# A change to a kernel

A Trainium2 kernel in Tile for eight cores. Each change is traced through the code before it is run; then its result is given, and at the end why.

## The inputs

From the reference program:

~~~python
D_MODEL = 2048
BATCH = 1
SEQ = 256
DEPTH = 1
GRID_W = 64
CTX_LEN = 256
EPS = 1e-6
MLA_HEADS = 8
MLA_NOPE = 128
MLA_ROPE = 64
MLA_V = 128
MLA_Q_RANK = 512
MLA_KV_RANK = 512
MLA_SCALE = (MLA_NOPE + MLA_ROPE) ** -0.5
ROPE_BASE = 10000.0
NA_HEADS = 4
NA_HEAD_DIM = 128
NA_KH = 8
NA_KW = 16
NA_SCALE = NA_HEAD_DIM ** -0.5
FN_GROUPS = 4
FN_CH = 128
MLA_WIDTH = MLA_HEADS * MLA_V
NA_WIDTH = NA_HEADS * NA_HEAD_DIM
FN_WIDTH = FN_GROUPS * FN_CH
MIX_WIDTH = MLA_WIDTH + NA_WIDTH + FN_WIDTH
IN_SPLITS = (MLA_Q_RANK, MLA_KV_RANK, MLA_ROPE, NA_WIDTH, NA_WIDTH, NA_WIDTH, FN_WIDTH)
IN_COLS = sum(IN_SPLITS)
D_FF = 5632
CONV_W = 3
Q_BLOCK = 128
kernel_name = 'hybrid_mla_natten_fnet_convffn_prefix'
_drawn_inputs = setup_float32
def setup_float32(seed: int = 0) -> dict:
    key = jax.random.key(0)
    ks = jax.random.split(key, 24)
    D = D_MODEL
    def nrm(k, shape, scale):
        return jax.random.normal(k, shape, jnp.float32) * scale
    return {
        'x': nrm(ks[0], (BATCH, SEQ, D), 1.0),
        'c': nrm(ks[1], (BATCH, D), 1.0),
        'ctx': nrm(ks[2], (BATCH, CTX_LEN, D), 1.0),
        'c_ctx': nrm(ks[3], (D,), 1.0),
        'w_mod': nrm(ks[4], (DEPTH, D, 6 * D), D ** -0.5),
        'b_mod': nrm(ks[5], (DEPTH, 6 * D), 0.02),
        'g_attn': 1.0 + nrm(ks[6], (DEPTH, D), 0.02),
        'g_ffn': 1.0 + nrm(ks[7], (DEPTH, D), 0.02),
        'w_in': nrm(ks[8], (DEPTH, D, IN_COLS), D ** -0.5),
        'g_q': 1.0 + nrm(ks[9], (DEPTH, MLA_Q_RANK), 0.02),
        'w_uq': nrm(ks[10], (DEPTH, MLA_Q_RANK, MLA_HEADS * (MLA_NOPE + MLA_ROPE)), MLA_Q_RANK ** -0.5),
        'g_kv': 1.0 + nrm(ks[11], (DEPTH, MLA_KV_RANK), 0.02),
        'w_ukv': nrm(ks[12], (DEPTH, MLA_KV_RANK, MLA_HEADS * (MLA_NOPE + MLA_V)), MLA_KV_RANK ** -0.5),
        'na_rpb': nrm(ks[13], (DEPTH, NA_HEADS, 2 * NA_KH - 1, 2 * NA_KW - 1), 0.1),
        'w_fnet': nrm(ks[14], (DEPTH, FN_GROUPS, FN_CH, FN_CH), FN_CH ** -0.5),
        'w_out': nrm(ks[15], (DEPTH, MIX_WIDTH, D), MIX_WIDTH ** -0.5),
        'w_up': nrm(ks[16], (DEPTH, D, 2 * D_FF), D ** -0.5),
        'conv_w': nrm(ks[17], (DEPTH, CONV_W, 2 * D_FF), CONV_W ** -0.5),
        'conv_b': nrm(ks[18], (DEPTH, 2 * D_FF), 0.02),
        'w_down': nrm(ks[19], (DEPTH, D_FF, D), D_FF ** -0.5),
        'g_final': 1.0 + nrm(ks[20], (D,), 0.02),
    }
def setup_float32(seed=0):
    import zlib
    import numpy as np
    out = dict(_drawn_inputs(seed))
    spreads = {}
    factors = {'g_attn': 8.0,
     'g_ffn': 3.832,
     'g_q': 8.0,
     'g_kv': 8.0,
     'na_rpb': 8.0,
     'conv_b': 4.87,
     'g_final': 2.891}
    for name, (base, spread) in spreads.items():
        noise = np.random.default_rng([zlib.crc32(name.encode()), seed]).standard_normal(out[name].shape)
        drawn = base * np.exp(spread * noise) if base else spread * noise
        out[name] = __import__('jax').numpy.asarray(drawn.astype(out[name].dtype))
    for name, factor in factors.items():
        out[name] = (out[name] * factor).astype(out[name].dtype)
    return out
def setup_inputs():
    return {k: jnp.asarray(v).astype(jnp.bfloat16) for k, v in setup_float32(0).items()}
~~~

## The kernel

This version passes the check below. Parts that the changes do not touch are left out, as marked.

~~~python
import math
import numpy as np
import ml_dtypes
import concourse.bass as bass
from concourse import mybir
from concourse.libnrt import PhysicalAddress, get_dma_mask_from_physical, logical_to_physical_core_id
BF = mybir.dt.bfloat16
F32 = mybir.dt.float32
HF = mybir.dt.float16
U16 = mybir.dt.uint16
ACT = mybir.ActivationFunctionType
OP = mybir.AluOpType
AX = mybir.AxisListType
EPS = 1e-6
MLA_SCALE = (128 + 64) ** -0.5
NA_SCALE = 128 ** -0.5
CORES = ("core_a", "core_b", "hbm")
GROUPS = [list(range(8))]
NEG = -1e30
def input_shard_spec():
    return {
        "x": (None, None, CORES),
        "ctx": (None, None, CORES),
        "w_out": (None, None, CORES),
        "w_down": (None, None, CORES),
        "w_uq": (None, None, CORES),
        "w_ukv": (None, None, CORES),
    }
def _constants():
# ... lines 30 to 36 left out
    J = np.zeros((128, 128))
# ... lines 38 to 43 left out
    C = (np.cos(a2) * s).reshape(2, 128, 2, 128)
    S = (-np.sin(a2) * s).reshape(2, 128, 2, 128)
# ... lines 46 to 60 left out
def kernel(tc, ins, outs):
# ... lines 62 to 68 left out
    V, A, T, G, SP = nc.vector, nc.scalar, nc.tensor, nc.gpsimd, nc.sync
    sync_dep = mybir.DependencyInfo(mybir.DependencyClass.Sync, mybir.DependencyReason.DATA)
    with tc.sbuf_pool(name="ov", bufs=1) as ov, tc.sbuf_pool(name="wt", bufs=1) as wp, tc.sbuf_pool(name="sb", bufs=1) as sb, \
            tc.psum_pool(name="ps", bufs=8) as pp, \
            tc.manual_schedule(engines={mybir.EngineType.PE, mybir.EngineType.DVE, mybir.EngineType.Activation, mybir.EngineType.SP, mybir.EngineType.Pool}):
        def psum(dt=F32):
            return pp.tile([128, 512 if dt == F32 else 1024], dt, tag="bank", name="bank")
        def st(shape, dt, name):
            return sb.tile(shape, dt, name=name)
        stream = []
        def wdma(out_ap, in_ap, after=None, ahead=1150000):
            d = SP.dma_start(out=out_ap, in_=in_ap)
            if after is not None:
                tc.add_manual_dep(d.ins, after.ins.name, sync_dep, reason="exchange first")
            run = in_ap.shape[-1] * 2
            size = 2 * math.prod(in_ap.shape) * (1 if run >= 512 else 2)
            total = 0
            for prev, n in reversed(stream):
                total += n
                if total >= ahead:
                    tc.add_manual_dep(d.ins, prev.ins.name, sync_dep, reason="stream depth")
                    break
            stream.append((d, size))
            return d
        dummy = st([128, 1], F32, "dummy")
        V.memset(dummy[:], 0.0)
        def preload(func, in_ap):
            A.activation(out=dummy[0:in_ap.shape[0], :], in_=in_ap, func=func, scale=0.0)
        pid = SP.partition_id()
        head = pid // 2
        half = pid % 2
        preload(ACT.Silu, dummy[:])
        xc = ov.tile([128, 4, 256], BF, name="xc", offset=72 * 1024)
        A.dma_start(out=xc[:, 0:2, :], in_=ins["x"][0].rearrange("(t p) c -> p t c", p=128))
        A.dma_start(out=xc[:, 2:4, :], in_=ins["ctx"][0].rearrange("(t p) c -> p t c", p=128))
        cc_raw = st([128, 2, 16], BF, "cc_raw")
        A.dma_start(out=cc_raw[:, 0, :], in_=ins["c"][0].rearrange("(p k) -> p k", p=128))
        A.dma_start(out=cc_raw[:, 1, :], in_=ins["c_ctx"].rearrange("(p k) -> p k", p=128))
        big = st([128, 576], BF, "big")
        G.dma_start(out=big[:], in_=t_big[:, :])
        og = ov.tile([128, 8, 256], HF, name="og", offset=0)
        nfg = ov.tile([128, 2, 8, 128], HF, name="nfg", offset=4 * 1024)
        cg = ov.tile([128, 8, 512], HF, name="cg", offset=8 * 1024)
        cst = st([128, 8, 4], F32, "cst")
        sst = st([128, 8, 4], F32, "sst")
        hT = ov.tile([128, 2, 8, 512], HF, name="hT", offset=16 * 1024 + 256)
        krT = st([64, 8, 64], HF, "krT")
        xg = st([128, 8, 520], U16, "xg")
        kvbA = ov.tile([128, 2, 512], HF, name="kvbA", offset=46 * 1024 + 256)
        kvbB = ov.tile([128, 2, 256], HF, name="kvbB", offset=48 * 1024 + 256)
        def open_block(bufs, n):
            cm = tc.collective(replica_groups=GROUPS, shared_outs=bufs, sems=n)
            return cm, cm.__enter__()
        def bcast(cc, i, dst, src, repeat):
            cc.remote_dma_broadcast_einops(dst, src, remote_sem=cc.sems[i], repeat=repeat)
            cc.wait_inc(cc.sems[i], 16, acquire=[dst])
        blk1, cc1 = open_block([og[:], nfg[:], cg[:], cst[:], sst[:], hT[:], krT[:], xg[:], kvbA[:], kvbB[:]], 12)
        prm = st([112, 128], BF, "prm")
        G.dma_start(out=prm[0:96, :], in_=ins["b_mod"][0].rearrange("(k p) -> k p", p=128))
        G.dma_start(out=prm[96:112, :], in_=ins["g_attn"][0].rearrange("(k p) -> k p", p=128))
        prm3 = st([96, 128], BF, "prm3")
        V.memset(prm3[:], 0.0)
        G.dma_start(out=prm3[0:4, :], in_=ins["g_q"][0].rearrange("(k p) -> k p", p=128))
        G.dma_start(out=prm3[4:8, :], in_=ins["g_kv"][0].rearrange("(k p) -> k p", p=128))
        G.dma_start(out=prm3[8:24, :], in_=ins["g_ffn"][0].rearrange("(k p) -> k p", p=128))
        G.dma_start(out=prm3[32:92, 0:31], in_=ins["na_rpb"][0].rearrange("h a b -> (h a) b"))
        ropek = st([64, 2, 64], F32, "ropek")
        ident, cosc, sinc = big[:, 0:128], big[:, 128:256], big[:, 256:384]
        maskc, J = big[:, 384:448], big[:, 448:576]
        vpid = V.partition_id()
        vhalf = vpid % 2
        tpid = T.partition_id()
        wm = ins["w_mod"][0].rearrange("(p k) (ch c) -> p k ch c", p=128, ch=6)
        wmod = {}
        for ch in (0, 1):
            wmod[ch] = ov.tile([128, 16, 256], BF, name=f"wmod{ch}", offset=(56 + 8 * ch) * 1024)
        for ch in (2, 4, 3, 5):
            wmod[ch] = wp.tile([128, 16, 256], BF, name=f"wmod{ch}", tag="wmodl", bufs=3)
        def ld_mod(ch, after=None):
            for kh in range(2):
                wdma(wmod[ch][:, kh * 8:kh * 8 + 8], wm[:, kh * 8:kh * 8 + 8, ch, bass.ds(pid * 256, 256)], after=after)
        ld_mod(1)
        ld_mod(0)
        wi = ins["w_in"][0].rearrange("(k p) c -> p k c", p=128)
        def w_in_tile(name, off, col, n=128):
            w = ov.tile([128, 16, n], BF, name=name, offset=off)
            def half_load(kh, after=None):
                wdma(w[:, kh * 8:kh * 8 + 8, :], wi[:, kh * 8:kh * 8 + 8, col], after=after)
            return w, half_load
        w_low, ld_low = w_in_tile("w_low", 32 * 1024 + 256, bass.ds(pid * 128, 128))
        w_a, ld_a = w_in_tile("w_a", 36 * 1024 + 256, bass.ds(head * 128 + half * 512 + 1600, 128))
        w_b, ld_b = w_in_tile("w_b", 42 * 1024 + 256, bass.ds(head * 128 + half * 1536 + 1088, 128))
        w_kr = ov.tile([128, 16, 64], BF, name="w_kr", offset=40 * 1024 + 256)
        ld_low(0)
        ld_low(1)
        SP.dma_start(out=ropek[:].rearrange("p a b -> p (a b)"), in_=t_own[bass.ds(pid * 64, 64), :])
        sqd = ov.tile([128, 4, 256], BF, name="sqd", offset=78 * 1024)
        ssp = st([128, 4], F32, "ssp")
        for tt in (0, 1):
            V.scalar_tensor_tensor(out=sqd[:, tt], in0=xc[:, tt], scalar=1.0, in1=xc[:, tt], op0=OP.mult, op1=OP.mult,
                                   accum_out=ssp[:, tt:tt + 1])
        for tt in (2, 3):
            A.activation(out=sqd[:, tt], in_=xc[:, tt], func=ACT.Square, accum_out=ssp[:, tt:tt + 1])
        cs = st([128, 16, 2], HF, "cs")
        A.activation(out=cs[:].rearrange("p k v -> p v k"), in_=cc_raw[:], func=ACT.Silu)
        preload(ACT.Sqrt, ssp[:, 2:3])
        identh = st([128, 128], HF, "identh")
        V.tensor_copy(identh[:], ident)
        identf = st([128, 128], F32, "identf")
        V.tensor_copy(identf[:], ident)
# ... lines 179 to 185 left out
        V.memset(epsb[:], EPS)
        def rsqrt_mean(dst, ss, n, shape, name):
            sq_ = st(shape, F32, name + "_sq")
            A.activation(out=sq_[:], in_=ss, func=ACT.Sqrt, bias=epsb[0:shape[0], :], scale=1.0 / n)
            V.reciprocal(out=dst, in_=sq_[:])
        bcast(cc1, 0, sst[:], ssp[:], "R p f -> S p R f")
        w_uq = wp.tile([128, 4, 192], BF, name="w_uq")
        w_ukv = wp.tile([128, 4, 256], BF, name="w_ukv")
        rope = st([128, 2, 2, 64], F32, "rope")
        def mod_cols(p, chs):
            for ch in chs:
                for t in range(2):
                    i = (ch * 2 + t) * 2
                    for k in range(16):
                        T.matmul(p[:, i:i + 2], lhsT=wmod[ch][:, k, t * 128:t * 128 + 128], rhs=cs[:, k, :],
                                 start=k == 0, stop=k == 15)
# ... lines 202 to 205 left out
        def mod0(kh):
            for t in range(2):
                for k in range(kh * 8, kh * 8 + 8):
                    T.matmul(pm0[t][:, 0:2], lhsT=wmod[0][:, k, t * 128:t * 128 + 128], rhs=cs[:, k, :], start=k == 0, stop=k == 15)
        ss0 = st([128, 4], F32, "ss0")
        V.tensor_reduce(out=ss0[:], in_=sst[:].rearrange("p s t -> p t s"), axis=AX.X, op=OP.add)
        rs0 = st([128, 4], F32, "rs0")
        rsqrt_mean(rs0[:], ss0[:], 2048, [128, 4], "rs0")
# ... lines 214 to 219 left out
        xn = ov.tile([128, 4, 256], HF, name="xn", offset=74 * 1024)
        for tt in range(4):
# ... lines 222 to 232 left out
        V.tensor_tensor(out=m1[:, 1], in0=pm1[:, 4:8].rearrange("p (t v) -> p t v", t=2),
                        in1=bown[:, 1, :].unsqueeze(2).to_broadcast([128, 2, 2]), op=OP.add)
        V.scalar_tensor_tensor(out=A1[:], in0=m1[:, 1], scalar=1.0, in1=gao[:].unsqueeze(2).to_broadcast([128, 2, 2]),
                               op0=OP.add, op1=OP.mult)
        mod0(1)
        pxr = psum(BF)
# ... lines 239 to 242 left out
        for t in range(2):
            V.tensor_scalar(out=m1[:, 0, t], in0=pm0[t][:, 0:2], scalar1=bown[:, 0, t:t + 1], scalar2=None, op0=OP.add)
        hown = ov.tile([128, 2, 512], HF, name="hown", offset=76 * 1024)
        for t in range(2):
            hi = V.tensor_scalar(out=hown[:, t, 0:256], in0=pxt[0][:, t * 256:t * 256 + 256], scalar1=A1[:, t, 0:1],
                                 scalar2=m1[:, 0, t, 0:1], op0=OP.mult, op1=OP.add)
            A.activation(out=hown[:, t, 256:512], in_=pxt[1][:, t * 256:t * 256 + 256], func=ACT.Identity,
                         scale=A1[:, t, 1:2], bias=m1[:, 0, t, 1:2])
            bcast(cc1, 1 + t, hT[:, t], hown[:, t], "R p f -> S p R f")
        A.copy(out=xsT[:].rearrange("p t c -> p (t c)"), in_=pxr[:, 0:512])
        def h_all(k):
            return hT[:, k % 2, k // 2, :]
        def h_x(k):
            return hT[:, k % 2, k // 2, 0:256]
        KS = list(range(0, 16, 2)) + list(range(1, 16, 2))
        def proj(out_, w, rhs):
            for k in KS:
                T.matmul(out_, lhsT=w[:, k, :], rhs=rhs(k), start=k == KS[0], stop=k == KS[-1])
        wdma(w_kr[:], wi[:, :, 1024:1088], after=hi)
        ld_a(0)
        ld_a(1)
# ... lines 264 to 266 left out
        rpbT = st([31, 5], BF, "rpbT")
        V.tensor_copy(rpbT[:], prmT3[0:31, bass.ds((vpid // 2) * 15 + 38 - vhalf * 2, 5)])
        gown = st([128, 1], F32, "gown")
        V.tensor_copy(gown[:], prmT3[:, bass.ds(vpid, 1)])
        gfo = st([128, 2], F32, "gfo")
        V.tensor_copy(gfo[:], prmT3[:, bass.ds(vpid * 2 + 8, 2)])
        pb = psum()
        pbv = pb[:, 0:320].rearrange("p (k i) -> p k i", i=5)
        def na_bias(lo, hi_):
            for kc in range(lo, hi_):
                T.matmul(pbv[0:64, kc, :], lhsT=J[0:31, 63 - kc:127 - kc], rhs=rpbT[:], start=True, stop=True)
        na_bias(0, 32)
        pw = psum()
        for _ in range(6):
            T.matmul(pw[:], lhsT=ident, rhs=big[:, 0:512], start=True, stop=True)
        pl = [psum(), psum()]
        for k in KS:
            for v in range(2):
                T.matmul(pl[v][:, 0:256], lhsT=w_low[:, k, :], rhs=h_all(k)[:, v * 256:v * 256 + 256], start=k == KS[0], stop=k == KS[-1])
        low = st([128, 512], HF, "low")
        lst = st([128, 4], F32, "lst")
        lowi = V.tensor_scalar(out=low[:, 0:256], in0=pl[0][:, 0:256], scalar1=gown[:], scalar2=None, op0=OP.mult)
        A.mul(out=low[:, 256:512], in_=pl[1][:, 0:256], mul=gown[:])
        lowsq = st([128, 512], HF, "lowsq")
# ... lines 291 to 293 left out
        def rope_nat(dst, pv, tab, t1, t2):
            V.tensor_tensor(out=t1, in0=pv, in1=tab[0], op=OP.mult)
            sv, rv, tv = [z.rearrange("p t (a b c) -> p t a b c", a=2, b=2) for z in (pv, tab[1], t2)]
            for b in range(2):
                V.tensor_tensor(out=tv[:, :, :, b, :], in0=sv[:, :, :, 1 - b, :], in1=rv[:, :, :, b, :], op=OP.mult)
            V.tensor_tensor(out=dst, in0=t1, in1=t2, op=OP.add)
        pkr = psum()
        for k in KS:
            T.matmul(pkr[0:64, 0:64], lhsT=hT[:, k % 2, k // 2, bass.ds(tpid * 64, 64)], rhs=w_kr[:, k, :],
                     start=k == KS[0], stop=k == KS[-1])
        na_bias(32, 64)
        nab = st([128, 4, 64], BF, "nab")
        pst = psum()
        for tt in range(4):
            T.matmul(pst[:, tt:tt + 1], lhsT=lowsq[:, tt * 128:tt * 128 + 128], rhs=onesh[:, 0:1], start=True, stop=True)
        V.tensor_copy(lst[:], pst[:, 0:4])
        bcast(cc1, 9, cst[:], lst[:], "R p f -> S p R f")
        krn = st([64, 64], HF, "krn")
        kt1 = st([64, 2, 64], F32, "kt1")
        rope_nat(krn[:].unsqueeze(1), pkr[0:64, 0:64].unsqueeze(1), (ropek[:, 0:1, :], ropek[:, 1:2, :]), kt1[:, 0:1, :], kt1[:, 1:2, :])
        for rl_ in range(2):
            V.tensor_tensor(out=nab[rl_ * 64:rl_ * 64 + 64], in0=pbv[0:64, :, 1 - rl_:5 - rl_].rearrange("p k i -> p i k"),
                            in1=maskc[0:64].unsqueeze(1).to_broadcast([64, 4, 64]), op=OP.add)
        w_fn = st([128, 128], BF, "w_fn")
        dft = st([128, 2, 2, 128], BF, "dft")
        wdma(w_ukv[:], ins["w_ukv"][0].rearrange("(k p) c -> p k c", p=128), after=lowi)
        wdma(w_uq[:], ins["w_uq"][0].rearrange("(k p) c -> p k c", p=128))
        wdma(rope[:].rearrange("p a b c -> p (a b c)"), t_rope[:, :])
        ld_b(0)
        ld_b(1)
        wdma(w_fn[:], ins["w_fnet"][0].rearrange("g c d -> (g c) d")[bass.ds(head * 128, 128), :])
        wdma(dft[:].rearrange("p a b c -> p (a b c)"), t_dft.rearrange("h p f -> (h p) f")[bass.ds(half * 128, 128), :])
        w_out = ov.tile([128, 16, 256], BF, name="w_out", offset=101 * 1024)
        wo = ins["w_out"][0].rearrange("(k p) c -> p k c", p=128)
        ld_mod(2)
        for kh in range(2):
            wdma(w_out[:, kh * 8:kh * 8 + 8], wo[:, kh * 8:kh * 8 + 8])
        ld_mod(4)
        ld_mod(3)
        prm2 = st([88, 64], BF, "prm2")
        for r0, src in ((0, ins["conv_w"][0]), (66, ins["conv_b"])):
            n = src.shape[0]
            for g in range(2):
                for v in range(n):
                    SP.dma_start(out=prm2[r0 + v * 22 + g * 11:r0 + v * 22 + g * 11 + 11, :],
                                 in_=src[v, bass.ds(pid * 704 + g * 5632, 704)].rearrange("(k p) -> k p", p=64))
        wu = ins["w_up"][0].rearrange("(k p) c -> p k c", p=128)
        w_up = ov.tile([128, 16, 1408], BF, name="w_up", offset=56 * 1024)
        def ld_up(gv, c0, cn, n, after=None):
            for kh in range(n):
                ks = slice(kh * 16 // n, (kh + 1) * 16 // n)
                wdma(w_up[:, ks, gv * 704 + c0:gv * 704 + c0 + cn],
                     wu[:, ks, bass.ds(pid * 704 + gv * 5632 + c0, cn)], after=after)
        ld_up(0, 0, 256, 2)
        def pair_send(i, buf):
            counts = set()
            for arm in tc.SwitchCoreId([mybir.EngineType.Pool]):
                r = arm.logical % 8
                to = logical_to_physical_core_id(arm.logical - r + (r ^ 1), arm.node_id_4, trn_type="TRN2")
                pa = PhysicalAddress.from_phys(to, node_id=arm.node_id_4)
                mask = get_dma_mask_from_physical(int(arm) % 128, to)
                counts.add(bin(mask).count("1"))
                ap = buf[:, r % 2, :]
                cc1.remote_dma(ap, ap, remote_sem=cc1.sems[i], pid=pa.pnc, routing_id=pa.rid, dma_engine_mask=mask)
            (n,) = counts
            cc1.wait_inc(cc1.sems[i], n, acquire=[buf[:]])
        pa = psum()
        for k in KS[:4]:
            T.matmul(pa[:], lhsT=w_a[:, k, :], rhs=h_all(k), start=k == KS[0], stop=False)
        p = psum(HF)
        T.transpose(p[0:64, 0:64], krn[:], identh[0:64, 0:64])
        krm = st([64, 64], HF, "krm")
        V.tensor_copy(krm[:], p[0:64, 0:64])
        bcast(cc1, 4, krT[:], krm[:], "R p f -> S p R f")
        for k in KS[4:]:
            T.matmul(pa[:], lhsT=w_a[:, k, :], rhs=h_all(k), start=False, stop=k == KS[-1])
        V.tensor_copy(kvbA[:, bass.ds(vhalf, 1), :], pa[:].unsqueeze(1))
        pair_send(10, kvbA)
        krTf = krT[:].rearrange("p r f -> p (r f)")
        na_kT, vT, fT = kvbA[:, 0, :], kvbA[:, 1, :], kvbB[:, 1, :]
        ssq = st([128, 6], F32, "ssq")
        V.tensor_reduce(out=ssq[:, 0:2], in_=cst[:, 0:4, 0:2].rearrange("p s t -> p t s"), axis=AX.X, op=OP.add)
        V.tensor_reduce(out=ssq[:, 2:6], in_=cst[:, 4:8, :].rearrange("p s t -> p t s"), axis=AX.X, op=OP.add)
        rqk = st([128, 6], F32, "rqk")
        rsqrt_mean(rqk[:], ssq[:], 512, [128, 6], "rqk")
        sq_sc = st([128, 2], F32, "sq_sc")
        V.tensor_scalar(out=sq_sc[:], in0=rqk[:, 0:2], scalar1=MLA_SCALE, scalar2=None, op0=OP.mult)
        def softmax_m(ps_in, scale_ap, scale_f, name):
            mx = st([128, 1], F32, name + "mx")
            V.tensor_reduce(out=mx[:], in_=ps_in, axis=AX.X, op=OP.max)
            nb = st([128, 1], F32, name + "nb")
            if scale_ap is not None:
                V.tensor_scalar(out=nb[:], in0=mx[:], scalar1=scale_ap, scalar2=-1.0, op0=OP.mult, op1=OP.mult)
            else:
                V.tensor_scalar(out=nb[:], in0=mx[:], scalar1=-scale_f, scalar2=None, op0=OP.mult)
            return nb
        def softmax_e(ps_in, scale_ap, scale_f, name, nb):
            e = sb.tile([128, 512], HF, name="sme", tag="sme", bufs=3)
            l = st([128, 1], F32, name + "l")
            A.activation(out=e[:], in_=ps_in, func=ACT.Exp, scale=scale_ap if scale_ap is not None else scale_f, bias=nb[:], accum_out=l[:])
            return e, l, name
        def softmax_a(*a):
            return softmax_e(*a, softmax_m(*a))
        def softmax_b(e, l, name):
            rl = st([128, 1], F32, name + "rl")
            V.reciprocal(out=rl[:], in_=l[:])
            pn = sb.tile([128, 512], HF, name="smp", tag="smp", bufs=2)
            V.tensor_scalar(out=pn[:], in0=e[:], scalar1=rl[:], scalar2=None, op0=OP.mult)
            return pn
        def p_transpose(pn, dstT, eng):
            ptp = psum(HF)
            for kt in range(4):
                T.transpose(ptp[:, kt * 128:kt * 128 + 128], pn[:, kt * 128:kt * 128 + 128], identh[:])
            src = ptp[:, 0:512].rearrange("p (k c) -> p k c", k=4)
            if eng is A:
                A.copy(out=dstT, in_=src)
            else:
                V.tensor_copy(dstT, src)
        kvn = st([128, 4, 256], HF, "kvn")
        for tp in range(2):
# ... lines 414 to 425 left out
        for tt in range(2):
# ... lines 427 to 430 left out
        for tt in range(4):
            T.transpose(ptk[:, tt * 128:tt * 128 + 128], kvn[:, tt, 0:128], identh[:])
        kT = st([128, 512], HF, "kT")
        A.copy(out=kT[:], in_=ptk[:, 0:512])
        preload(ACT.Exp, rqk[:, 0:1])
        qn = st([128, 2, 192], HF, "qn")
        V.tensor_copy(qn[:, :, 0:128], pv[:, :, 0:128])
        qt1 = st([128, 2, 64], F32, "qt1")
        qt2 = st([128, 2, 64], F32, "qt2")
        rope_nat(qn[:, :, 128:192], pv[:, :, 128:192], (rope[:, 0], rope[:, 1]), qt1[:], qt2[:])
        pqf = psum()
        for k in KS[:8]:
            T.matmul(pqf[:, 0:256], lhsT=w_b[:, k, :], rhs=h_x(k), start=k == KS[0], stop=False)
        ptq = psum(HF)
        for tt in range(2):
            T.transpose(ptq[:, tt * 128:tt * 128 + 128], qn[:, tt, 0:128], identh[:])
        for tt in range(2):
            T.transpose(ptq[0:64, 256 + tt * 128:256 + tt * 128 + 128], qn[:, tt, 128:192], identh[:])
        qT = st([128, 256], HF, "qT")
        qrT = st([64, 256], HF, "qrT")
        V.tensor_copy(qT[:], ptq[:, 0:256])
        V.tensor_copy(qrT[:], ptq[0:64, 256:512])
        pms = []
        for tt in range(2):
            p = psum()
            T.matmul(p[:], lhsT=qT[:, tt * 128:tt * 128 + 128], rhs=kT[:], start=True, stop=False)
            T.matmul(p[:], lhsT=qrT[:, tt * 128:tt * 128 + 128], rhs=krTf, start=False, stop=True)
            pms.append(p)
        for k in KS[8:]:
            T.matmul(pqf[:, 0:256], lhsT=w_b[:, k, :], rhs=h_x(k), start=False, stop=k == KS[-1])
        mla_s = [softmax_a(pms[tt][:], sq_sc[:, tt:tt + 1], None, f"mla{tt}") for tt in range(2)]
        V.tensor_copy(kvbB[:, bass.ds(vhalf, 1), :], pqf[:, 0:256].unsqueeze(1))
        pair_send(11, kvbB)
        ptv = psum(HF)
        for tt in range(4):
            T.transpose(ptv[:, tt * 128:tt * 128 + 128], vT[:, tt * 128:tt * 128 + 128], identh[:])
        p = psum()
        T.matmul(p[:, 0:128], lhsT=cosc, rhs=w_fn[:], start=True, stop=True)
        T.matmul(p[:, 128:256], lhsT=sinc, rhs=w_fn[:], start=True, stop=True)
        gfn = st([128, 256], HF, "gfn")
        A.copy(out=gfn[:], in_=p[:, 0:256])
        pT = st([128, 4, 256], HF, "pT")
        po = psum()
        omsg = st([128, 256], HF, "omsg")
        for tt in range(2):
            mp = softmax_b(*mla_s[tt])
            p_transpose(mp, pT[:, :, tt * 128:tt * 128 + 128], V)
            for kt in range(4):
                T.matmul(po[:, tt * 128:tt * 128 + 128], lhsT=kvn[:, kt, 128:256], rhs=pT[:, kt, tt * 128:tt * 128 + 128],
                         start=kt == 0, stop=kt == 3)
        A.copy(out=omsg[:], in_=po[:, 0:256])
        bcast(cc1, 6, og[:], omsg[:], "R p f -> S p R f")
        na_v = st([128, 4, 128], HF, "na_v")
        V.tensor_copy(na_v[:].rearrange("p a b -> p (a b)"), ptv[:, 0:512])
        na_qT = st([128, 128], HF, "na_qT")
        V.tensor_scalar(out=na_qT[:], in0=kvbB[:, 0, bass.ds(vhalf * 128, 128)], scalar1=NA_SCALE, scalar2=None, op0=OP.mult)
        pn = psum()
        T.matmul(pn[:, 0:256], lhsT=ident, rhs=nab[:].rearrange("p a k -> p (a k)"), start=True, stop=False)
        T.matmul(pn[:, 0:256], lhsT=na_qT[:], rhs=na_kT[:, 0:256], start=False, stop=True)
        T.matmul(pn[:, 256:512], lhsT=na_qT[:], rhs=na_kT[:, 256:512], start=True, stop=True)
        p = psum()
        for lb in range(2):
            T.matmul(p[:, lb * 256:lb * 256 + 256], lhsT=fT[:, lb * 128:lb * 128 + 128], rhs=gfn[:], start=True, stop=True)
        na_m = softmax_m(pn[:], None, 1.0, "na")
        na_s = softmax_e(pn[:], None, 1.0, "na", na_m)
        Hf = st([128, 2, 2, 128], HF, "Hf")
        A.copy(out=Hf[:].rearrange("p a b c -> p (a b c)"), in_=p[:])
        na_p = softmax_b(*na_s)
        pm2 = psum()
        mod_cols(pm2, (2,))
        npT = st([128, 4, 128], HF, "npT")
        p_transpose(na_p, npT[:], V)
        po2 = psum()
        for i, (lb, c) in enumerate([(0, 0), (1, 0), (0, 1), (1, 1)]):
            T.matmul(po2[:, 128:256], lhsT=Hf[:, lb, c, :], rhs=dft[:, c, lb, :], start=i == 0, stop=i == 3)
        for kt in range(4):
            T.matmul(po2[:, 0:128], lhsT=na_v[:, kt, :], rhs=npT[:, kt, :], start=kt == 0, stop=kt == 3)
        nfmsg = st([128, 2, 128], HF, "nfmsg")
        V.tensor_copy(nfmsg[:].rearrange("p a b -> p (a b)"), po2[:, 0:256])
        bcast(cc1, 5, nfg[:], nfmsg[:], "R p a f -> S p a R f")
        pm2v = pm2[:, 8:20].rearrange("p (a b) -> p a b", b=2)[:, :, 0]
        m2 = st([128, 6], F32, "m2")
        A2 = st([128, 2], F32, "A2")
        x1T = st([128, 2, 256], F32, "x1T")
        x1sq = st([128, 2, 256], HF, "x1sq")
        xmsg = st([128, 520], U16, "xmsg")
        xmb = xmsg[:, 0:516].bitcast(BF)
        px = [psum(), psum()]
        for kq in range(2):
            if kq == 1:
                mod_cols(pm2, (4, 3))
            for t in range(2):
                for kt in range(kq * 8, kq * 8 + 8):
                    if kt < 8:
                        rhs = og[:, kt, :]
                    else:
                        a, h = (kt - 8) // 4, (kt - 8) % 4
                        rhs = nfg[:, a, 2 * h:2 * h + 2, :]
                    T.matmul(px[t][:, 0:256], lhsT=w_out[:, kt, t * 128:t * 128 + 128], rhs=rhs, start=kt == 0, stop=kt == 15)
        V.tensor_tensor(out=m2[:, 0:2], in0=pm2v[:, 0:2], in1=bown[:, 2, :], op=OP.add)
        V.tensor_tensor(out=m2[:, 2:4], in0=pm2v[:, 2:4], in1=bown[:, 3, :], op=OP.add)
        V.tensor_tensor(out=m2[:, 4:6], in0=pm2v[:, 4:6], in1=bown[:, 4, :], op=OP.add)
        V.scalar_tensor_tensor(out=A2[:], in0=m2[:, 4:6], scalar=1.0, in1=gfo[:], op0=OP.add, op1=OP.mult)
        for t in range(2):
            V.tensor_copy(xmb[:, t * 258 + 256:t * 258 + 258], m2[:, 2 + t:3 + t].to_broadcast([128, 2]))
        ps1 = psum()
        for t in range(2):
            V.scalar_tensor_tensor(out=x1T[:, t, :], in0=px[t][:, 0:256], scalar=m2[:, t:t + 1], in1=xsT[:, t, :],
                                   op0=OP.mult, op1=OP.add)
            A.activation(out=x1sq[:, t, :], in_=x1T[:, t, :], func=ACT.Square)
            xi = V.tensor_scalar(out=xmb[:, t * 258:t * 258 + 256], in0=x1T[:, t, :], scalar1=A2[:, t:t + 1], scalar2=None, op0=OP.mult)
            if t == 0:
                bcast(cc1, 7, xg[:, :, 0:258], xmsg[:, 0:258], "R p f -> S p R f")
                ld_up(1, 0, 256, 2, after=xi)
        for tt in range(2):
            for t in range(2):
                T.matmul(ps1[:, tt:tt + 1], lhsT=x1sq[:, t, tt * 128:tt * 128 + 128], rhs=onesh[:, 0:1], start=t == 0, stop=t == 1)
        V.tensor_copy(xmsg[:, 516:520].bitcast(F32), ps1[:, 0:2])
        bcast(cc1, 8, xg[:, :, 258:520], xmsg[:, 258:520], "R p f -> S p R f")
        xgv = xg[:, :, 0:516].bitcast(BF).rearrange("p r (t c) -> p r t c", t=2)
        xgst = xg[:, :, 516:520].bitcast(F32)
        for gv in range(2):
            ld_up(gv, 256, 448, 4)
        wd = ins["w_down"][0].rearrange("(s q) c -> s q c", q=704)
        w_dn = ov.tile([128, 5, 8, 256], BF, name="w_dn", offset=24 * 1024)
        w_dh = ov.tile([64, 8, 256], BF, name="w_dh", offset=44 * 1024)
        for j in range(5):
            wdma(w_dn[:, j], wd[:, j * 128:j * 128 + 128, :].rearrange("s p c -> p s c"))
        wdma(w_dh[:], wd[:, 640:704, :].rearrange("s p c -> p s c"))
        wdma(wmod[5][:], wm[:, :, 5, bass.ds(pid * 256, 256)])
        gfr = st([1, 256], BF, "gfr")
        SP.dma_start(out=gfr[:], in_=ins["g_final"].rearrange("(a c) -> a c", a=1)[:, bass.ds(pid * 256, 256)])
        ss1 = st([128, 2], F32, "ss1")
        V.tensor_reduce(out=ss1[:], in_=xgst.rearrange("p s t -> p t s"), axis=AX.X, op=OP.add)
        rs1 = st([128, 2], F32, "rs1")
        rsqrt_mean(rs1[:], ss1[:], 2048, [128, 2], "rs1")
        preload(ACT.Silu, rs1[:, 0:1])
        dg = st([128, 2, 128], F32, "dg")
        for tt in range(2):
            V.tensor_scalar(out=dg[:, tt, :], in0=identf[:], scalar1=rs1[:, tt:tt + 1], scalar2=None, op0=OP.mult)
        blk1.__exit__(None, None, None)
        w_mix = ov.tile([128, 16, 128], BF, name="w_mix", offset=48 * 1024)
        actg = ov.tile([128, 5, 8, 256], BF, name="actg", offset=0 * 1024)
        acth = ov.tile([64, 8, 256], BF, name="acth", offset=20 * 1024)
        ygt = [ov.tile([128, 8, 258], U16, name=f"yg{tt}", offset=101 * 1024 + tt * 4128) for tt in range(2)]
        blk2, cc2 = open_block([actg[:], acth[:], ygt[0][:], ygt[1][:]], 8)
        rsb = st([128, 256], F32, "rsb")
        def up_mm(j):
            p = psum()
            for i in range(16):
                k = 2 * (i % 8) + i // 8
                if j < 5:
                    w = w_up[:, k, j * 128:j * 128 + 128]
                elif j < 10:
                    w = w_up[:, k, 704 + (j - 5) * 128:704 + (j - 4) * 128]
                else:
                    w = w_mix[:, k, :]
                T.matmul(p[:, 0:257], lhsT=w, rhs=xgv[:, k // 2, k % 2, 0:257], start=i == 0, stop=i == 15)
            return p
        def up_a(j, p):
            P = sb.tile([128, 258], F32, name="P", tag="P", bufs=3)
            V.tensor_tensor(out=P[:, 1:257], in0=p[:, 0:256], in1=rsb[:], op=OP.mult)
            V.tensor_scalar(out=P[:, 0:258:257], in0=p[:, 256:257].to_broadcast([128, 2]), scalar1=-1.0, scalar2=None, op0=OP.mult)
            bb = sb.tile([128, 1], F32, name="bb", tag="bb", bufs=3)
            V.scalar_tensor_tensor(out=bb[:], in0=p[:, 256:257], scalar=cws[:, j:j + 1], in1=cvp[:, 3, j:j + 1], op0=OP.mult, op1=OP.add)
            u = sb.tile([128, 256], F32, name="u", tag="u", bufs=6)
            A.activation(out=u[:], in_=P[:, 1:257], func=ACT.Identity, scale=cvp[:, 1, j:j + 1], bias=bb[:])
            return P, u
        def up_b(j, P, u):
            V.scalar_tensor_tensor(out=u[:], in0=P[:, 0:256], scalar=cvp[:, 0, j:j + 1], in1=u[:], op0=OP.mult, op1=OP.add)
            V.scalar_tensor_tensor(out=u[:], in0=P[:, 2:258], scalar=cvp[:, 2, j:j + 1], in1=u[:], op0=OP.mult, op1=OP.add)
            us[j] = u
            if j < 5 or j == 10:
                sg = ov.tile([128, 256], F32, name=f"sg{j}", offset=(52 + {4: 0, 10: 1}.get(j, j)) * 1024)
                n = 128 if j < 5 else 64
                A.activation(out=sg[0:n], in_=u[0:n], func=ACT.Silu)
                sgs[j] = sg
# ... lines 608 to 611 left out
        def gate(j, sg, vv, n):
            am = sb.tile([128, 256], BF, name="am", tag="am", bufs=3)
            V.tensor_tensor(out=am[0:n], in0=sg[0:n], in1=vv, op=OP.mult)
            dst = actg[:, j] if j < 5 else acth[:]
            bcast(cc2, j, dst, am[0:n], "R p f -> S p R f")
        x1n = st([128, 2, 256], F32, "x1n")
        order = [0, 1, 5, 6, 2, 3, 4, 7, 8, 9, 10]
        pend, mid, us, sgs = [], [], {}, {}
        def stage_a():
            jj, p = pend.pop(0)
            mid.append((jj, *up_a(jj, p)))
        for n, j in enumerate(order):
            pend.append((j, up_mm(j)))
            if n == 0:
                prb = psum()
                T.matmul(prb[:, 0:256], lhsT=onesf[:], rhs=dg[:].rearrange("p a b -> p (a b)"), start=True, stop=True)
                V.tensor_copy(rsb[:], prb[:, 0:256])
                p = psum(BF)
# ... lines 630 to 657 left out
        def down_mms(pd, tt, j):
            for s in range(8):
                if j < 5:
                    l, r = actg[:, j, s, tt * 128:tt * 128 + 128], w_dn[:, j, s, :]
                else:
                    l, r = acth[:, s, tt * 128:tt * 128 + 128], w_dh[:, s, :]
                T.matmul(pd[:, 0:256], lhsT=l, rhs=r, start=(j == 0 and s == 0), stop=(j == 5 and s == 7))
        yo = ov.tile([128, 2, 2048], BF, name="yo", offset=64 * 1024)
        def finish(pd, tt):
            x2 = ov.tile([128, 256], F32, name=f"x2{tt}", offset=72 * 1024 + tt * 1024)
            ymsg = ov.tile([128, 258], U16, name=f"ymsg{tt}", offset=74 * 1024 + tt * 1024)
            x2q = ov.tile([128, 256], BF, name=f"x2q{tt}", offset=81 * 1024 + tt * 512)
# ... lines 670 to 678 left out
        def store(yg, tt):
            ss2 = st([128, 1], F32, f"ss2{tt}")
            V.tensor_reduce(out=ss2[:], in_=yg[:, :, 256:258].bitcast(F32).rearrange("p s t -> p t s"), axis=AX.X, op=OP.add)
            rs2 = st([128, 1], F32, f"rs2{tt}")
            rsqrt_mean(rs2[:], ss2[:], 2048, [128, 1], f"rs2{tt}")
            yov = yo[:, tt].rearrange("p (r c) -> p r c", r=8)
            V.tensor_scalar(out=yov[:, 0:5], in0=yg[:, 0:5, 0:256].bitcast(BF), scalar1=rs2[:], scalar2=None, op0=OP.mult)
            A.mul(out=yov[:, 5:8], in_=yg[:, 5:8, 0:256].bitcast(BF), mul=rs2[:])
            SP.dma_start(out=out[0, tt * 128:tt * 128 + 128, :], in_=yo[:, tt])
# ... lines 688 to 691 left out
        for tt in range(2):
# ... lines 693 to 715 left out
~~~

## The check

Each version is built for the chip and then run in the instruction-level simulator with its race detector on. The run must end, and the outputs must be finite and agree with the reference within bounds. A version can fail by a data race, a semaphore race, a deadlock, NaN or inf, wrong values, a read of memory that it has not written, or a refusal by the build. The simulator fills memory that was never written with NaN and refuses most reads of bytes that still belong to an earlier tile. Tile gives a tile its slot at its first write; tiles of one tag take their slots in the order in which the code first writes them, while other ready work may be reordered; a deadlock over slots is found when the kernel is built.

## Change 1, to the kernel above

~~~diff
--- before.py
+++ after.py
@@ -138,6 +138,9 @@
         vpid = V.partition_id()
         vhalf = vpid % 2
         tpid = T.partition_id()
+        thalf = tpid % 2
+        apid = A.partition_id()
+        ahalf = apid % 2
         wm = ins["w_mod"][0].rearrange("(p k) (ch c) -> p k ch c", p=128, ch=6)
         wmod = {}
         for ch in (0, 1):
@@ -312,8 +315,9 @@
         kt1 = st([64, 2, 64], F32, "kt1")
         rope_nat(krn[:].unsqueeze(1), pkr[0:64, 0:64].unsqueeze(1), (ropek[:, 0:1, :], ropek[:, 1:2, :]), kt1[:, 0:1, :], kt1[:, 1:2, :])
         for rl_ in range(2):
-            V.tensor_tensor(out=nab[rl_ * 64:rl_ * 64 + 64], in0=pbv[0:64, :, 1 - rl_:5 - rl_].rearrange("p k i -> p i k"),
-                            in1=maskc[0:64].unsqueeze(1).to_broadcast([64, 4, 64]), op=OP.add)
+            V.scalar_tensor_tensor(out=nab[rl_ * 64:rl_ * 64 + 64], in0=pbv[0:64, :, 1 - rl_:5 - rl_].rearrange("p k i -> p i k"),
+                                   scalar=1.0 / NA_SCALE, in1=maskc[0:64].unsqueeze(1).to_broadcast([64, 4, 64]),
+                                   op0=OP.mult, op1=OP.add)
         w_fn = st([128, 128], BF, "w_fn")
         dft = st([128, 2, 2, 128], BF, "dft")
         wdma(w_ukv[:], ins["w_ukv"][0].rearrange("(k p) c -> p k c", p=128), after=lowi)
@@ -325,18 +329,10 @@
         wdma(dft[:].rearrange("p a b c -> p (a b c)"), t_dft.rearrange("h p f -> (h p) f")[bass.ds(half * 128, 128), :])
         w_out = ov.tile([128, 16, 256], BF, name="w_out", offset=101 * 1024)
         wo = ins["w_out"][0].rearrange("(k p) c -> p k c", p=128)
-        ld_mod(2)
         for kh in range(2):
             wdma(w_out[:, kh * 8:kh * 8 + 8], wo[:, kh * 8:kh * 8 + 8])
+        ld_mod(2)
         ld_mod(4)
-        ld_mod(3)
-        prm2 = st([88, 64], BF, "prm2")
-        for r0, src in ((0, ins["conv_w"][0]), (66, ins["conv_b"])):
-            n = src.shape[0]
-            for g in range(2):
-                for v in range(n):
-                    SP.dma_start(out=prm2[r0 + v * 22 + g * 11:r0 + v * 22 + g * 11 + 11, :],
-                                 in_=src[v, bass.ds(pid * 704 + g * 5632, 704)].rearrange("(k p) -> k p", p=64))
         wu = ins["w_up"][0].rearrange("(k p) c -> p k c", p=128)
         w_up = ov.tile([128, 16, 1408], BF, name="w_up", offset=56 * 1024)
         def ld_up(gv, c0, cn, n, after=None):
@@ -344,7 +340,6 @@
                 ks = slice(kh * 16 // n, (kh + 1) * 16 // n)
                 wdma(w_up[:, ks, gv * 704 + c0:gv * 704 + c0 + cn],
                      wu[:, ks, bass.ds(pid * 704 + gv * 5632 + c0, cn)], after=after)
-        ld_up(0, 0, 256, 2)
         def pair_send(i, buf):
             counts = set()
             for arm in tc.SwitchCoreId([mybir.EngineType.Pool]):
@@ -358,17 +353,16 @@
             (n,) = counts
             cc1.wait_inc(cc1.sems[i], n, acquire=[buf[:]])
         pa = psum()
-        for k in KS[:4]:
-            T.matmul(pa[:], lhsT=w_a[:, k, :], rhs=h_all(k), start=k == KS[0], stop=False)
+        def a_mm(lo, hi_):
+            for k in KS[lo:hi_]:
+                T.matmul(pa[:], lhsT=w_a[:, k, :], rhs=h_all(k), start=k == KS[0], stop=k == KS[-1])
+        a_mm(0, 4)
         p = psum(HF)
         T.transpose(p[0:64, 0:64], krn[:], identh[0:64, 0:64])
         krm = st([64, 64], HF, "krm")
         V.tensor_copy(krm[:], p[0:64, 0:64])
         bcast(cc1, 4, krT[:], krm[:], "R p f -> S p R f")
-        for k in KS[4:]:
-            T.matmul(pa[:], lhsT=w_a[:, k, :], rhs=h_all(k), start=False, stop=k == KS[-1])
-        V.tensor_copy(kvbA[:, bass.ds(vhalf, 1), :], pa[:].unsqueeze(1))
-        pair_send(10, kvbA)
+        a_mm(4, 8)
         krTf = krT[:].rearrange("p r f -> p (r f)")
         na_kT, vT, fT = kvbA[:, 0, :], kvbA[:, 1, :], kvbB[:, 1, :]
         ssq = st([128, 6], F32, "ssq")
@@ -438,9 +432,7 @@
         qt1 = st([128, 2, 64], F32, "qt1")
         qt2 = st([128, 2, 64], F32, "qt2")
         rope_nat(qn[:, :, 128:192], pv[:, :, 128:192], (rope[:, 0], rope[:, 1]), qt1[:], qt2[:])
-        pqf = psum()
-        for k in KS[:8]:
-            T.matmul(pqf[:, 0:256], lhsT=w_b[:, k, :], rhs=h_x(k), start=k == KS[0], stop=False)
+        a_mm(8, 12)
         ptq = psum(HF)
         for tt in range(2):
             T.transpose(ptq[:, tt * 128:tt * 128 + 128], qn[:, tt, 0:128], identh[:])
@@ -450,49 +442,55 @@
         qrT = st([64, 256], HF, "qrT")
         V.tensor_copy(qT[:], ptq[:, 0:256])
         V.tensor_copy(qrT[:], ptq[0:64, 256:512])
+        a_mm(12, 16)
+        ka = A.copy(out=kvbA[:, bass.ds(ahalf, 1), :], in_=pa[:].unsqueeze(1))
+        pair_send(10, kvbA)
         pms = []
         for tt in range(2):
             p = psum()
             T.matmul(p[:], lhsT=qT[:, tt * 128:tt * 128 + 128], rhs=kT[:], start=True, stop=False)
             T.matmul(p[:], lhsT=qrT[:, tt * 128:tt * 128 + 128], rhs=krTf, start=False, stop=True)
             pms.append(p)
-        for k in KS[8:]:
-            T.matmul(pqf[:, 0:256], lhsT=w_b[:, k, :], rhs=h_x(k), start=False, stop=k == KS[-1])
+        pqf = psum()
+        for k in KS:
+            T.matmul(pqf[:, 0:256], lhsT=w_b[:, k, :], rhs=h_x(k), start=k == KS[0], stop=k == KS[-1])
         mla_s = [softmax_a(pms[tt][:], sq_sc[:, tt:tt + 1], None, f"mla{tt}") for tt in range(2)]
-        V.tensor_copy(kvbB[:, bass.ds(vhalf, 1), :], pqf[:, 0:256].unsqueeze(1))
+        kb = A.copy(out=kvbB[:, bass.ds(ahalf, 1), :], in_=pqf[:, 0:256].unsqueeze(1))
         pair_send(11, kvbB)
-        ptv = psum(HF)
-        for tt in range(4):
-            T.transpose(ptv[:, tt * 128:tt * 128 + 128], vT[:, tt * 128:tt * 128 + 128], identh[:])
-        p = psum()
-        T.matmul(p[:, 0:128], lhsT=cosc, rhs=w_fn[:], start=True, stop=True)
-        T.matmul(p[:, 128:256], lhsT=sinc, rhs=w_fn[:], start=True, stop=True)
-        gfn = st([128, 256], HF, "gfn")
-        A.copy(out=gfn[:], in_=p[:, 0:256])
         pT = st([128, 4, 256], HF, "pT")
         po = psum()
         omsg = st([128, 256], HF, "omsg")
         for tt in range(2):
             mp = softmax_b(*mla_s[tt])
             p_transpose(mp, pT[:, :, tt * 128:tt * 128 + 128], V)
+            if tt == 0:
+                ptv = psum(HF)
+                for t4 in range(4):
+                    T.transpose(ptv[:, t4 * 128:t4 * 128 + 128], vT[:, t4 * 128:t4 * 128 + 128], identh[:])
+            else:
+                p = psum()
+                T.matmul(p[:, 0:128], lhsT=cosc, rhs=w_fn[:], start=True, stop=True)
+                T.matmul(p[:, 128:256], lhsT=sinc, rhs=w_fn[:], start=True, stop=True)
+                gfn = st([128, 256], HF, "gfn")
+                A.copy(out=gfn[:], in_=p[:, 0:256])
             for kt in range(4):
                 T.matmul(po[:, tt * 128:tt * 128 + 128], lhsT=kvn[:, kt, 128:256], rhs=pT[:, kt, tt * 128:tt * 128 + 128],
                          start=kt == 0, stop=kt == 3)
-        A.copy(out=omsg[:], in_=po[:, 0:256])
+        oi = A.copy(out=omsg[:], in_=po[:, 0:256])
         bcast(cc1, 6, og[:], omsg[:], "R p f -> S p R f")
-        na_v = st([128, 4, 128], HF, "na_v")
-        V.tensor_copy(na_v[:].rearrange("p a b -> p (a b)"), ptv[:, 0:512])
-        na_qT = st([128, 128], HF, "na_qT")
-        V.tensor_scalar(out=na_qT[:], in0=kvbB[:, 0, bass.ds(vhalf * 128, 128)], scalar1=NA_SCALE, scalar2=None, op0=OP.mult)
+        ld_mod(3, after=oi)
         pn = psum()
+        na_qT = kvbB[:, 0, bass.ds(thalf * 128, 128)]
         T.matmul(pn[:, 0:256], lhsT=ident, rhs=nab[:].rearrange("p a k -> p (a k)"), start=True, stop=False)
-        T.matmul(pn[:, 0:256], lhsT=na_qT[:], rhs=na_kT[:, 0:256], start=False, stop=True)
-        T.matmul(pn[:, 256:512], lhsT=na_qT[:], rhs=na_kT[:, 256:512], start=True, stop=True)
+        T.matmul(pn[:, 0:256], lhsT=na_qT, rhs=na_kT[:, 0:256], start=False, stop=True)
+        T.matmul(pn[:, 256:512], lhsT=na_qT, rhs=na_kT[:, 256:512], start=True, stop=True)
         p = psum()
         for lb in range(2):
             T.matmul(p[:, lb * 256:lb * 256 + 256], lhsT=fT[:, lb * 128:lb * 128 + 128], rhs=gfn[:], start=True, stop=True)
-        na_m = softmax_m(pn[:], None, 1.0, "na")
-        na_s = softmax_e(pn[:], None, 1.0, "na", na_m)
+        na_m = softmax_m(pn[:], None, NA_SCALE, "na")
+        na_s = softmax_e(pn[:], None, NA_SCALE, "na", na_m)
+        na_v = st([128, 4, 128], HF, "na_v")
+        V.tensor_copy(na_v[:].rearrange("p a b -> p (a b)"), ptv[:, 0:512])
         Hf = st([128, 2, 2, 128], HF, "Hf")
         A.copy(out=Hf[:].rearrange("p a b c -> p (a b c)"), in_=p[:])
         na_p = softmax_b(*na_s)
@@ -506,8 +504,16 @@
         for kt in range(4):
             T.matmul(po2[:, 0:128], lhsT=na_v[:, kt, :], rhs=npT[:, kt, :], start=kt == 0, stop=kt == 3)
         nfmsg = st([128, 2, 128], HF, "nfmsg")
-        V.tensor_copy(nfmsg[:].rearrange("p a b -> p (a b)"), po2[:, 0:256])
+        ni = V.tensor_copy(nfmsg[:].rearrange("p a b -> p (a b)"), po2[:, 0:256])
         bcast(cc1, 5, nfg[:], nfmsg[:], "R p a f -> S p a R f")
+        prm2 = st([88, 64], BF, "prm2")
+        for r0, src in ((0, ins["conv_w"][0]), (66, ins["conv_b"])):
+            n = src.shape[0]
+            for g in range(2):
+                for v in range(n):
+                    SP.dma_start(out=prm2[r0 + v * 22 + g * 11:r0 + v * 22 + g * 11 + 11, :],
+                                 in_=src[v, bass.ds(pid * 704 + g * 5632, 704)].rearrange("(k p) -> k p", p=64))
+        ld_up(0, 0, 256, 2)
         pm2v = pm2[:, 8:20].rearrange("p (a b) -> p a b", b=2)[:, :, 0]
         m2 = st([128, 6], F32, "m2")
         A2 = st([128, 2], F32, "A2")
@@ -541,7 +547,6 @@
             xi = V.tensor_scalar(out=xmb[:, t * 258:t * 258 + 256], in0=x1T[:, t, :], scalar1=A2[:, t:t + 1], scalar2=None, op0=OP.mult)
             if t == 0:
                 bcast(cc1, 7, xg[:, :, 0:258], xmsg[:, 0:258], "R p f -> S p R f")
-                ld_up(1, 0, 256, 2, after=xi)
         for tt in range(2):
             for t in range(2):
                 T.matmul(ps1[:, tt:tt + 1], lhsT=x1sq[:, t, tt * 128:tt * 128 + 128], rhs=onesh[:, 0:1], start=t == 0, stop=t == 1)
@@ -549,6 +554,7 @@
         bcast(cc1, 8, xg[:, :, 258:520], xmsg[:, 258:520], "R p f -> S p R f")
         xgv = xg[:, :, 0:516].bitcast(BF).rearrange("p r (t c) -> p r t c", t=2)
         xgst = xg[:, :, 516:520].bitcast(F32)
+        ld_up(1, 0, 256, 2, after=xi)
         for gv in range(2):
             ld_up(gv, 256, 448, 4)
         wd = ins["w_down"][0].rearrange("(s q) c -> s q c", q=704)
~~~

### Trace

1. Hunks, in order.
 - (a) Adds `thalf` from `tpid`, and `apid`/`ahalf` on the Activation engine.
 - (b) `nab` now holds `pbv * (1/NA_SCALE) + maskc`.
 - (c) `w_out` loads before `ld_mod(2)`; `ld_mod(3)`, the `prm2` loads and `ld_up(0, 0, 256, 2)` leave this place.
 - (d) `pa` is filled through `a_mm` in pieces (0,4), (4,8), (8,12), (12,16).
 - (e) The first half of `pqf` leaves the place before `ptq`; it becomes a whole loop after `pms`.
 - (f) `kvbA` and `kvbB` are written by `A.copy` at `ahalf`; `pair_send(10)` moves later.
 - (g) `ptv` and `gfn` work moves inside the MLA `tt` loop.
 - (h) `ld_mod(3, after=oi)` is placed after the `og` broadcast.
 - (i) `na_qT` becomes a view of `kvbB`; the softmax uses `NA_SCALE`; `na_v` is copied later.
 - (j) `prm2` and `ld_up(0, ...)` come after `nfmsg`; `ld_up(1, 0, 256, 2, after=xi)` comes after broadcast 8.

2. Is `nab` still a legal VectorE operation? For rl_=0, out is `nab[0:64]`, in0 is `pbv[0:64, :, 1:5]` turned to [64,4,64], and in1 is the mask broadcast to [64,4,64]. For rl_=1, out is `nab[64:128]` and in0 takes columns 0:4. The tensor inputs are one from PSUM and one from SBUF, both starting at partition 0. The Trainium skill's PSUM page allows at most one PSUM tensor input to a VectorE instruction, and that holds here. The scalar is an fp32 immediate. The output is bf16 in SBUF, so the PSUM write-dtype rule is not touched.

3. Does the algebra agree? Before, the logits were `bias + mask + (q*s)·k` with softmax scale 1.0. Now `pn[:, 0:256]` holds `bias/s + mask + q·k`, and `pn[:, 256:512]` holds `q·k`. `softmax_m(..., NA_SCALE, "na")` gives nb = -s*max, and `softmax_e` computes exp(s*x - s*max) in all 512 columns. The context half, which has no bias, is scaled too. The printed `NEG` is -1e30; if `maskc` uses it, a masked entry becomes about -8.8e28, finite, and its exp is 0. The left-out `_constants` holds the mask itself, but only its scale matters here. The bf16 rounding of `bias/s` has the same relative size as before. Unscaled q in fp16 is already how `kvbB` stored it, and q·k sums in fp32. The values agree.

4. Does the q view choose the right half? `kvbB[:, 0, bass.ds(thalf * 128, 128)]` has shape [128,128]: core 0 takes columns 0:128, core 1 takes 128:256, core 6 takes 0:128. The old line used `vhalf`, also the partition id mod 2. A register-offset stationary operand already exists in `lhsT=hT[:, k % 2, k // 2, bass.ds(tpid * 64, 64)]`. The dtype HF equals that of the old `na_qT` tile. The bytes come from `kb` (own half) or from the peer, and `cc1.wait_inc(..., acquire=[buf[:]])` names the whole buffer, so the PE read is behind that wait. Slot 0 is the one read for q both before and after.

5. Are the Activation writes well formed? `kvbA[:, bass.ds(ahalf, 1), :]` is [128,1,512] and `pa[:].unsqueeze(1)` is [128,1,512]; for `kvbB` both sides are [128,1,256]. ScalarE may read PSUM and write SBUF. Core 3 writes slot 1, which is `buf[:, r % 2, :]` with r=3 in `pair_send`, so the sent slot is the written slot. The copy precedes the send in the code, and the send reads the buffer, so Tile orders it by that read.

6. Is the `pa` accumulation intact? KS is 0,2,...,14,1,...,15. `a_mm(0,4)` issues k=0,2,4,6 with start on k=0; (4,8) issues 8..14; (8,12) issues 1,3,5,7; (12,16) issues 9,11,13,15 with stop on 15. Sixteen matmuls, one start, one stop. The skill's PSUM page says that `first_mm` clears bits only in its own bank and quadrants; interleaved `ptq`, `ptk` and the others are separate bank tiles, so `pa` keeps its bits. `pqf` also runs all sixteen in one go.

7. Can the eight banks deadlock? `pa` now lives until `ka`. Lines 414 to 425 and 427 to 430 are left out, so their tiles cannot be counted exactly. The old code held `pqf` open across `ptq` and both `pms`; now `pa` stays open across the kv part and `ptq`, and is closed before `pms`. `ka` needs only `a_mm(12, 16)`, and no PE work before that reads `kvbA`. After it, `pms[0]`, `pms[1]` and `pqf` are freed by the two Exp activations and `kb`. Next first writes: ptp0, `ptv`, `po`, ptp1, the gfn bank, `pn`, the `Hf` bank. At the `Hf` bank the ones not freeable by earlier code are `ptv`, `po` until `oi`, `pn` and the bank itself: four at most. `na_v` frees `ptv` after `na_m`, which needs only `pn`. With at most four of the eight banks held there, an evacuation that waits for a later bank, as `na_v` does for `pn`, can still run.

8. Does an engine order close a cycle?
 - PE at `ptv` (inside tt=0) waits for exchange 10, which was sent after `ka`; `ka` stands before the Exps on the Activation queue and needs only PE work already issued.
 - Activation order is `kT`, the Exp preload, `ka`, Exp 0, Exp 1, `kb`, `gfn`, `oi`, na Exp, `Hf`. `gfn` needs matmuls that stand before po's second half, and `oi` needs that half.
 - VectorE order is maxima, softmax_b 0, pT, softmax_b 1, pT, `na_m`, `na_v`, softmax_b na. `na_m` needs `pn`, which needs exchange 11 from `kb`; `kb` needs only Exps and `pqf`.
 - Pool order is 4, 10, 11, 6, 5, 7, 8 on every core, so both members of a pair meet the same sequence.

 No arc points forward.

9. Does the SP queue stall on `after=oi`? Behind `ld_mod(3)` come `prm2`, `ld_up`, `w_dn`, `wmod[5]`. What `oi` needs (`w_uq`, `w_ukv`, `rope`, `w_a`, `w_b`, `w_fn`) is issued earlier. `mod_cols(pm2, (2,))` needs `ld_mod(2)`, earlier too. `mod_cols(pm2, (4, 3))` comes after `oi` and simply waits. First writes of `wmodl` run 2, 4, 3, 5 with three slots; 5 waits for the reads of chunk 2, which precede it.

10. What of the second moved dependence? `xi` after the loop is the t=1 instruction, so `ld_up(1, 0, 256, 2, after=xi)` waits for it. It needs `px`, `m2` and `w_out`, none of which come from this load. `w_up` spans 56 to 100 KiB over tiles used early (`wmod0`, `xc`, `hown`); a later load only makes the overlap easier. The first printed reader is `up_mm`, after all the `ld_up` calls.

11. Is `prm2` read before its new place? No printed line reads it. The printed consumers of the conv tables, `cvp` and `cws`, sit in `up_a` and `up_b`, called after the moved loads; the transpose itself probably lies in lines 630 to 657, which are left out. The inner `n`, `g`, `v` names are reassigned before later use, and `ka`, `kb`, `ni` stay unused.

12. Weighing: no fault is found on the printed lines. The riskiest new access is PE reading `kvbB` directly at a register offset while the peer writes into that buffer; `cc1.wait_inc(cc1.sems[i], n, acquire=[buf[:]])` closes it. The left-out bank use around the kv part leaves a small deadlock doubt. The forecast is that the version will pass.

Verdict before the run: it passes the check (chance of passing: 87 in 100).

### Result

The version passed the check.

## Why change 1 passed

A near version read memory that it had not written, or went out of bounds:

~~~text
concourse.bass_interp.WorkerFailure: Worker process crashed during simulation: 1 (exit code 1), 2 (exit code 1), 7 (exit code 1)
Worker 1 raised RuntimeError: Attempt to read data for sbuf tensor wmod2_152 (id: 25) accessed memory that's uninitialized
(The other workers' errors are in this exception's `raised`, and on stderr.)
~~~

From that version to this one:

~~~diff
--- before.py
+++ after.py
@@ -332,4 +332,6 @@
         for kh in range(2):
             wdma(w_out[:, kh * 8:kh * 8 + 8], wo[:, kh * 8:kh * 8 + 8])
+        ld_mod(2)
+        ld_mod(4)
         wu = ins["w_up"][0].rearrange("(k p) c -> p k c", p=128)
         w_up = ov.tile([128, 16, 1408], BF, name="w_up", offset=56 * 1024)
@@ -477,4 +479,5 @@
         oi = A.copy(out=omsg[:], in_=po[:, 0:256])
         bcast(cc1, 6, og[:], omsg[:], "R p f -> S p R f")
+        ld_mod(3, after=oi)
         pn = psum()
         na_qT = kvbB[:, 0, bass.ds(thalf * 128, 128)]
@@ -504,7 +507,4 @@
         ni = V.tensor_copy(nfmsg[:].rearrange("p a b -> p (a b)"), po2[:, 0:256])
         bcast(cc1, 5, nfg[:], nfmsg[:], "R p a f -> S p a R f")
-        ld_mod(2)
-        ld_mod(4)
-        ld_mod(3, after=oi)
         prm2 = st([88, 64], BF, "prm2")
         for r0, src in ((0, ins["conv_w"][0]), (66, ins["conv_b"])):
~~~

The easiest place to break is the moved modulation loads, because `mod_cols(pm2, (2,))` reads `wmod[2]` before the `nfmsg` copy and its broadcast. In this version `ld_mod(2)` and `ld_mod(4)` stand right after the `w_out` loads, so the code writes `wmod[2]` before that reader. `ld_mod(3, after=oi)` follows `bcast(cc1, 6, og[:], omsg[:], "R p f -> S p R f")`, still ahead of `mod_cols(pm2, (4, 3))`.

The near version differs only in these loads: all three stood after `bcast(cc1, 5, nfg[:], nfmsg[:], "R p a f -> S p a R f")`. Its matmuls on `wmod[ch][:, k, t * 128:t * 128 + 128]` with `ch` = 2 were traced before any write to that tile, so no dependence held them back. The message names exactly that tile: `wmod2_152`, "memory that's uninitialized". The rule comes from the code and the message: a read traced ahead of the tile's first write has no earlier writer to wait for.

The two pair exchanges, of which only `pair_send(10, kvbA)` moved, hold for another reason. `acquire=[buf[:]]` makes this core's later reads of `kvbA` and `kvbB`, the direct PE read of `na_qT` included, wait for the pair's count.

On a chip. No chip run of this version is shown, and a pass in the simulator leaves that open.

The trace in hindsight. Step 9 decided it: it placed `ld_mod(2)` ahead of `mod_cols(pm2, (2,))`, the order the near version broke, though it spoke of queue stalls rather than of an unwritten read.

Step 12's "while the peer writes into that buffer" names a hazard that it then closes: the peer sends `buf[:, r % 2, :]`, so on an odd core it fills slot 0, which `na_qT` reads, and `acquire=[buf[:]]` holds the PE read until that count.

Step 7's bank count rested partly on the left-out kv lines; the pass settles that doubt for the build and simulator. Step 11 guessed that the reader of `prm2` lies in left-out lines; the pass agrees with it. Step 3 left the mask's constants unseen.

To carry over. When a change moves weight loads later in a Tile kernel, find each tile's first reader in code order and check that every load of that tile still stands before it.
